# A change to a kernel

A Trainium2 kernel in raw Bass. Each change is traced through the code before it is run; then its result is given, and at the end why.

## The inputs

From the reference program:

~~~python
D_MODEL = 1024
BATCH = 1
SEQ = 512
DEPTH = 2
DEC_BATCH = 8
DEC_SEQ = 8
PAST_LEN = 1024
PAGE_SIZE = 128
HEAD_DIM = 64
N_HEADS_FOX = D_MODEL // (2 * HEAD_DIM)
N_HEADS_DIFF = D_MODEL // (4 * HEAD_DIM)
DIFF_VDIM = 2 * HEAD_DIM
FOX_WIDTH = N_HEADS_FOX * HEAD_DIM
DIFF_QK_WIDTH = N_HEADS_DIFF * 2 * HEAD_DIM
DIFF_V_WIDTH = N_HEADS_DIFF * DIFF_VDIM
L0_KV_WIDTH = FOX_WIDTH + DIFF_QK_WIDTH
N_HEADS_DSA = D_MODEL // HEAD_DIM
N_KV_DSA = N_HEADS_DSA // 4
IDX_HEADS = 4
IDX_DIM = 64
TOPK_MAX = 256
D_FF = ((8 * D_MODEL + 3 * 256 - 1) // (3 * 256)) * 256
ROPE_THETA = 10000.0
Q_BLOCK = 128
LAMBDA_INIT = 0.8 - 0.6 * math.exp(-0.3 * 0)
FORGET_BIAS_CENTER = 2.0
EPS = 1e-6
L0_WIDTHS = (FOX_WIDTH, FOX_WIDTH, FOX_WIDTH, N_HEADS_FOX, DIFF_QK_WIDTH, DIFF_QK_WIDTH, DIFF_V_WIDTH)
L1_WIDTHS = (N_HEADS_DSA * HEAD_DIM, N_KV_DSA * HEAD_DIM, N_KV_DSA * HEAD_DIM, IDX_HEADS * IDX_DIM, IDX_DIM, IDX_HEADS)
kernel_name = 'hybrid_fox_diff_dsa_step'
~~~

The reference program's inputs, by name, type and shape:

~~~text
x_prompt: float32 [1, 512, 1024]
x_sample: float32 [8, 8, 1024]
cache_l0_k: float32 [80, 128, 1024]
cache_l0_v: float32 [80, 128, 1024]
cache_l0_logf: float32 [80, 128, 8]
cache_l1_k: float32 [80, 128, 4, 64]
cache_l1_v: float32 [80, 128, 4, 64]
cache_l1_kidx: float32 [80, 128, 64]
page_table: int32 [8, 8]
attn_norm0: float32 [1024]
w_in0: float32 [1024, 3080]
b_f0: float32 [8]
qn_fox0: float32 [64]
kn_fox0: float32 [64]
qn_diff0: float32 [64]
kn_diff0: float32 [64]
lam_q1_0: float32 [64]
lam_k1_0: float32 [64]
lam_q2_0: float32 [64]
lam_k2_0: float32 [64]
subln0: float32 [128]
w_out0: float32 [1024, 1024]
ffn_norm0: float32 [1024]
w_gate0: float32 [1024, 2816]
w_up0: float32 [1024, 2816]
w_down0: float32 [2816, 1024]
attn_norm1: float32 [1024]
w_in1: float32 [1024, 1860]
qn_dsa1: float32 [64]
kn_dsa1: float32 [64]
w_out1: float32 [1024, 1024]
ffn_norm1: float32 [1024]
w_gate1: float32 [1024, 2816]
w_up1: float32 [1024, 2816]
w_down1: float32 [2816, 1024]
~~~

## The kernel

This version passes the check below. Parts that the changes do not touch are left out, as marked.

~~~python
from contextlib import ExitStack
import math
import numpy as np
import concourse.bass as bass
from concourse import mybir
P = 128
D_MODEL, SEQ, DEC_BATCH, DEC_SEQ = 1024, 512, 8, 8
PAST_LEN, PAGE_SIZE, HEAD_DIM = 1024, 128, 64
N_PAGES = PAST_LEN // PAGE_SIZE
SAMP = DEC_BATCH * DEC_SEQ
TOK = SEQ + SAMP
WIDE = TOK + SAMP
PT = SEQ // P
NT = PT + 1
KC = D_MODEL // P
D_FF = ((8 * D_MODEL + 3 * 256 - 1) // (3 * 256)) * 256
FC = D_FF // P
HALF = HEAD_DIM // 2
FOX = D_MODEL // (2 * HEAD_DIM)
# ... lines 20 to 23 left out
KEYS = PAST_LEN + DEC_SEQ
BANK = 512
# ... lines 26 to 33 left out
AX = mybir.AxisListType.X
# ... lines 35 to 38 left out
ds = bass.ds
# ... lines 40 to 42 left out
    shape = list(ap.shape)
# ... lines 44 to 46 left out
    cols, at = [], {}
# ... lines 48 to 51 left out
        at[name] = (sum(c.shape[1] for c in cols), a.shape[1])
# ... lines 53 to 82 left out
class Steps:
    def __init__(self, eng, sem, before=0):
        self.eng, self.sem, self.before, self.n = eng, sem, before, 0
    def ok(self, ins):
        self.n += 1
        return ins.then_inc(self.sem, 1)
    def wait(self):
        self.eng.wait_ge(self.sem, self.before + self.n)
# ... lines 91 to 95 left out
        self.K, self.tiles, self.issued, self.counts, self.landed = K, [], 0, [0, 0], []
# ... lines 97 to 134 left out
    def ready(self, eng, n, more=0):
# ... lines 136 to 164 left out
        self.nc, self.K, self.gain, self.rows_ready, self.banks = nc, K, gain, rows_ready, banks
        names = ("squared", "mean_ok", "rstd_ok", "scaled", "turned", "out_act", "out_dve", "gain_in")
        self.S = {x: K.sem(f"{tag}_{x}") for x in names}
        sb = lambda name, shape: mem.enter_context(nc.sbuf_tensor(f"{tag}_{name}", shape, F32))
# ... lines 169 to 226 left out
        for u, src, hi, _, _ in self.pieces(t):
# ... lines 228 to 230 left out
        for u, src, hi, lo, below in self.pieces(t):
# ... lines 232 to 237 left out
    rows_in = [K.sem(f"rows_landed_{t}") for t in range(NT)]
    const, small = K.sem("const_landed"), K.sem("small_landed")
# ... lines 240 to 253 left out
        block = mem.enter_context(nc.Block())
# ... lines 255 to 270 left out
        def _(act):
            for t in range(NT):
                norm.square_of(act, t)
            norm.out_hi(act, 0)
            norm.out_hi(act, 1)
            W.hi(act, 0)
            for t in range(2, NT):
                norm.out_hi(act, t)
        @block.gpsimd
        def _(pool):
            pool.wait_ge(const, 16)
            for t in range(NT):
                norm.root_of(pool, t)
# ... lines 284 to 295 left out
            dve.tensor_copy(K.ident_bf[:, :], K.c("ident"))
# ... lines 297 to 299 left out
        def _(pe):
            pe.wait_ge(const, 16)
            for t in range(NT):
                norm.turn(pe, t)
# ... lines 304 to 318 left out
def project(nc, K, parts, tag, side=None):
    names = ("multiplied", "squared", "mean_ok", "rstd_ok", "gained", "psum_free", "roped", "scaled", "turned",
             "tables", "turned_out", "copied", "chain", "copies_stored", "passed", "lower_out", "whole")
    S = {n: K.sem(f"{tag}_{n}") for n in names}
# ... lines 323 to 360 left out
        for n, _ in p.tiles[:-1]:
# ... lines 362 to 366 left out
        for n, _ in p.tiles[:-1] if t == 0 else p.tiles[-1:] if t == NT - 1 else ():
# ... lines 368 to 376 left out
    with ExitStack() as mem:
        sb = lambda name, shape: mem.enter_context(nc.sbuf_tensor(f"{tag}_{name}", shape, F32))
# ... lines 379 to 398 left out
        block = mem.enter_context(nc.Block())
# ... lines 400 to 405 left out
        def _(sp):
            tiles = [n for p in parts for n, _ in p.tiles]
            for i, n in enumerate(tiles):
                W.load_up_to(sp, n + 2)
                if gates is not None:
                    gates.sync(sp, i)
            if gates is not None:
                gates.end_sync(sp)
# ... lines 414 to 539 left out
        def _(dve):
            s = Steps(dve, S["chain"])
# ... lines 542 to 603 left out
            def rotate(i, src):
# ... lines 605 to 621 left out
                if p.heads == 5 * HEAD_DIM:
                    for e in range(2):
                        at, other = (p.heads - HEAD_DIM + x * HALF for x in (e, 1 - e))
# ... lines 625 to 664 left out
class ForgetGates:
    CUTS = (0, 2 * P, TOK)
    def __init__(self, nc, K, mem, rows):
        self.nc, self.K, self.rows = nc, K, rows
# ... lines 669 to 671 left out
        self.S = {n: K.sem("gates_" + n) for n in names}
        self.S["pages_in"] = nc.alloc_semaphore(name="gates_pages_in")
        sb = lambda name, shape, dt=F32: mem.enter_context(nc.sbuf_tensor("gates_" + name, shape, dt))
        self.w_hi, self.w_lo = sb("w_hi", [P, KC, FOX], F32R), sb("w_lo", [P, KC, FOX], F32R)
        self.low, self.e = sb("low", [P, NT, FOX]), sb("e", [P, NT, FOX])
        pages = sb("pages", [P, PAGE_SIZE * FOX])
# ... lines 678 to 684 left out
        bank = K.ps[:, 5, :]
# ... lines 686 to 691 left out
    def tensor(self, pe, slot):
        K, S = self.K, self.S
# ... lines 694 to 704 left out
        if slot == 4:
            pe.wait_ge(S["copied"], 2)
            for t in range(NT):
                n, half = rows_of(t), int(t * P >= self.CUTS[1])
                at = t * P - self.CUTS[half]
# ... lines 710 to 728 left out
        K, S = self.K, self.S
# ... lines 730 to 745 left out
        K = self.K
# ... lines 747 to 753 left out
        K, S = self.K, self.S
        s = self.chain = Steps(dve, S["chain"])
# ... lines 756 to 768 left out
        K, S, s = self.K, self.S, self.chain
# ... lines 770 to 823 left out
        K, S, scr = self.K, self.S, self.K.fox_rows
# ... lines 825 to 839 left out
def prompt_attention(nc, K, tag, q_at, k_at, v_at, gates, mask, mixed, sample_top=None, early_keys=None, retired=(), prompt_top=None):
    names = ("scored", "shifted", "exped", "summed", "scaled", "blended", "turned_0", "turned_1", "out_0", "out_1",
             "weighed", "read_out", "finished", "chain")
    S = {n: K.sem(f"{tag}_{n}") for n in names}
# ... lines 844 to 849 left out
    with ExitStack() as mem:
        sb = lambda name, shape: mem.enter_context(nc.sbuf_tensor(f"{tag}_{name}", shape, F32))
        probs = sb("probs", [P, 3, 2, SEQ])
        probs_t = sb("probs_t", [P, 3, 2, SEQ])
        minus, total, scale = (sb(x, [P, 2 * n]) for x in ("minus", "total", "scale"))
        block = mem.enter_context(nc.Block())
        O, R = K.ps[:, 6, :], K.ps[:, 7, :]
# ... lines 857 to 861 left out
        def _(pe):
            def scores(u):
# ... lines 864 to 892 left out
            def weigh(u):
# ... lines 894 to 923 left out
        def _(act):
            def exps(u):
# ... lines 926 to 930 left out
                for i in range(2):
                    act.activation(keys_of(u, i), K.ps[:, 2 * (u % 2) + i, 0:width(u)], ACT.Exp,
                                   bias=minus[:, 2 * u + i:2 * u + i + 1],
                                   accum_out=total[:, 2 * u + i:2 * u + i + 1]).then_inc(S["exped"], 1)
# ... lines 935 to 943 left out
            def finish(u):
                p, qt = units[u]
                if qt == PT - 1:
                    act.wait_ge(S["weighed"], u + 1)
                    act.activation(K.att[:, p, 0:SEQ], O, ACT.Copy)\
                       .then_inc(S["finished"] if mixed(p) else S["read_out"], 1)
# ... lines 950 to 958 left out
            def _(pool):
                for lo, hi in number_runs(retired):
                    pool.sem_clear(range(lo, hi))
                for u, (p, _) in enumerate(units):
                    if mixed(p):
                        pool.wait_ge(S["exped"], 2 * u + 1)
                        pool.wait_ge(S["summed"], u + 1)
                        pool.tensor_scalar(keys_of(u, 0), keys_of(u, 0), scale[:, 2 * u:2 * u + 1], None, ALU.mult)\
                            .then_inc(S["scaled"], 1)
        @block.vector
        def _(dve):
            s = Steps(dve, S["chain"])
# ... lines 971 to 978 left out
            def sums(u):
                dve.wait_ge(S["exped"], 2 * u + 2)
                dve.reciprocal(scale[:, 2 * u:2 * u + 2], total[:, 2 * u:2 * u + 2]).then_inc(S["summed"], 1)
                if mixed(units[u][0]):
                    dve.wait_ge(S["summed"], u + 1)
                    s.ok(dve.tensor_scalar(scale[:, 2 * u + 1:2 * u + 2], scale[:, 2 * u + 1:2 * u + 2],
                                           K.minus_lam[:, 0:1], None, ALU.mult))
# ... lines 986 to 991 left out
            def finish(u):
                p, qt = units[u]
                if not mixed(p) and qt == PT - 1:
                    dve.wait_ge(S["read_out"], n_plain[u + 1] // PT)
                    dve.wait_ge(S["weighed"], u + 1)
                    dve.tensor_tensor(K.att[:, p, 0:SEQ], K.att[:, p, 0:SEQ], R, ALU.mult).then_inc(S["finished"], 1)
# ... lines 998 to 1010 left out
        def _(sp):
            if early_keys is not None:
                early_keys.load(sp)
            if sample_top is not None:
                sample_top.store(sp)
class EarlyKeys:
    def __init__(self, K, tag, cache_k, first_at):
        self.K, self.cache_k = K, cache_k
        self.k_in = [K.sem(f"{tag}_k_in_{j}") for j in range(N_PAGES)]
# ... lines 1020 to 1022 left out
        self.pages = [(K.kt0[:, :], raw)[j // 4][:, (j % 4) * width:(j % 4 + 1) * width] if first_at is None else
                      raw[:, first_at + j * width:first_at + (j + 1) * width] for j in range(N_PAGES)]
# ... lines 1025 to 1031 left out
        self.K, self.views, self.squares, self.banks = K, views, squares, banks
        names = ("squared", "summed", "mean_ok", "rstd_ok", "spread", "normed")
        self.S = {x: K.sem(f"{name}_{x}") for x in names}
        self.n = len(views)
        self.per = squares[0].shape[1] // P
        self.sums = sums[:, 0:self.n * self.per]
# ... lines 1038 to 1081 left out
def sample_attention(nc, K, tag, cache_k, cache_v, new_v, row_bias, bias_sel, width, chunks, fill_q, new_k, new_mask,
                     coef, out, early=None):
# ... lines 1084 to 1086 left out
    S = {n: K.sem(f"{tag}_{n}") for n in names}
    k_in = [K.sem(f"{tag}_k_in_{j}") for j in range(N_PAGES)] if early is None else early.k_in
    v_in = [K.sem(f"{tag}_v_in_{j}") for j in range(N_PAGES)]
# ... lines 1090 to 1093 left out
    rows4 = [slice(32 * i, 32 * i + 32) for i in range(4)]
    group_chunks = [(2 * i, 2 * i + 1) if chunks == KC else (i // 2,) for i in range(4)]
    vw = width // 4
    with ExitStack() as mem:
        sb = lambda name, shape: mem.enter_context(nc.sbuf_tensor(f"{tag}_{name}", shape, F32))
        kslot = sb("kslot", [P, N_PAGES, width])
        vslot = sb("vslot", [P, N_PAGES, width])
        kt = [half.rearrange("p (c n) -> p c n", n=BANK)[:, 0:chunks, :] for half in (K.kt0[:, :], K.w_raw.rearrange("p a n -> p (a n)"))]
        qz = sb("qz", [P, chunks, P])
        vnew = sb("vnew", [DEC_SEQ, width])
        bias = mem.enter_context(nc.sbuf_tensor(f"{tag}_bias", [DEC_SEQ, KEYS], bias_sel.dtype))
        knew = sb("knew", [P, chunks, DEC_SEQ])
        snew = sb("snew", [P, DEC_SEQ])
        probs = sb("probs", [P, KEYS])
        pt = sb("pt", [P, N_PAGES, P])
        ptn = sb("ptn", [DEC_SEQ, P])
        st = sb("st", [P, 10])
        o_sb = sb("o_sb", [P, max(vw, P)])
# ... lines 1112 to 1121 left out
        block = mem.enter_context(nc.Block())
        SC, NEWS, NEWT, O = K.ps[:, 2:4, :], K.ps[:, 4, 0:DEC_SEQ], K.ps[0:DEC_SEQ, 4, P:2 * P], K.ps[:, 7, 0:vw]
        OT = K.ps[:, 4, 2 * P:4 * P].rearrange("p (x n) -> p x n", x=2)
# ... lines 1125 to 1130 left out
        def _(sp):
# ... lines 1132 to 1134 left out
            def load_k(b, ids, pages_of):
                for j in pages_of:
                    i = [n for n, (pages, _) in enumerate(units) if j in pages][-1]
                    sp.wait_ge(S["turned_dve"] if i % 2 else S["turned_act"], b * half_units + i // 2 + 1)
                    sp.dma_start(kslot[:, j, :], cache_k[ds(ids[j], 1), :, :].rearrange("a k d -> (a k) d"))\
                      .then_inc(k_in[j], 16)
# ... lines 1141 to 1143 left out
            def load_v(b, ids, pages_of):
                if pages_of[0] == 0:
                    sp.wait_ge(S["weighed"], b + 1)
                    sp.dma_start(vnew[:, :], new_v(b)).then_inc(S["new_v_in"], 16)
                    if is_first(b) and early.kt_elsewhere:
                        sp.wait_ge(S["scored"], 4)
                for j in pages_of:
                    sp.dma_start(vslot[:, j, :], cache_v[ds(ids[j], 1), :, :].rearrange("a k d -> (a k) d"))\
                      .then_inc(v_in[j], 16)
            ids = page_ids(0)
# ... lines 1154 to 1156 left out
            for b in range(LAST):
# ... lines 1158 to 1163 left out
                ids = next_ids
            load_v(LAST, ids, range(N_PAGES))
        @block.tensor
        def _(pe):
            def turn_k(b, which):
                for i in which:
                    pages, cs = units[i]
                    for j in pages:
                        pe.wait_ge(k_in[j], b * 16 + 16)
                    pe.wait_ge(S["kt_dve"] if i % 2 else S["kt_act"], b * half_units + i // 2 + 1)
                    for x, (j, c) in enumerate((j, c) for c in cs for j in pages):
                        page = early.pages[j] if is_first(b) else kslot[:, j, :]
                        ins = pe.transpose(K.ps[:, i % 2, x * P:(x + 1) * P], page[:, c * P:(c + 1) * P], K.c("ident"))
                    ins.then_inc(S["turned_dve"] if i % 2 else S["turned_act"], 1)
            def score_groups(dst, bias_row, keys_at):
                pe.matmul(dst, bias_sel, bias_row, start=True, stop=True)
                for x in range(len(group_chunks[0])):
                    for i in range(4):
                        c = group_chunks[i][x]
                        ins = pe.matmul(dst[rows4[i], :], qz[:, c, rows4[i]], keys_at(c), start=False,
                                        stop=True, skip_group_check=True)
                ins.then_inc(S["scored"], 1)
            def scores(b):
                pe.wait_ge(S["q_ok"], b + 1)
                pe.wait_ge(S["bias_in"], b * 16 + 16)
                for g in range(2):
                    pe.wait_ge(S["kt_act"], (b * 2 + g + 1) * (half_units // 2) + 1)
                    pe.wait_ge(S["kt_dve"], (b * 2 + g + 1) * (half_units // 2) + 1)
                    if g == 1:
                        pe.wait_ge(S["o_read"], b + 1)
                    score_groups(SC[:, g, :], bias[:, g * BANK:(g + 1) * BANK], lambda c: (kt_first if is_first(b) else kt)[g][:, c, :])
                score_groups(NEWS, bias[:, PAST_LEN:KEYS], lambda c: knew[:, c, :])
            def turn_probs(b):
                for g in range(2):
                    pe.wait_ge(S["exped"], b * 3 + (1, 3)[g])
                    for j in range(4):
                        ins = pe.transpose(K.ps[:, 5 + g, j * P:(j + 1) * P],
                                           probs[:, (4 * g + j) * P:(4 * g + j + 1) * P], K.c("ident"))
                    if g == 1:
                        ins = pe.transpose(NEWT, probs[:, PAST_LEN:KEYS], K.c("ident"))
                    ins.then_inc(S["pt_turned"], 1)
            def weigh(b):
                pe.wait_ge(S["new_v_in"], b * 16 + 16)
                pe.wait_ge(S["o_copied"], b + 1)
                pe.wait_ge(S["pt_act"], b + 1)
                pe.wait_ge(S["pt_dve"], b + 1)
                for j in range(N_PAGES):
                    pe.wait_ge(v_in[j], b * 16 + 16)
# ... lines 1212 to 1217 left out
                ins.then_inc(S["weighed"], 1)
            def turn_o(b):
                pe.wait_ge(S["o_copied"], b + 2)
                for x in range(0, vw, P):
                    ins = pe.transpose(OT[:, x // P, :], o_sb[:, x:x + P], K.c("ident"))
                ins.then_inc(S["o_turned"], 1)
            pe.sem_inc(S["turned_act"], half_units)
            pe.sem_inc(S["turned_dve"], half_units)
            pe.sem_inc(S["weighed"], 1)
            pe.sem_inc(S["scored"], 1)
            pe.sem_inc(S["o_read"], 1)
# ... lines 1229 to 1248 left out
        def kt_out(eng, i, b):
            pages, cs = units[i]
            g = pages[0] // 4
            eng.wait_ge(S["turned_dve"] if i % 2 else S["turned_act"], (b + 1) * half_units + i // 2 + 1)
            j0 = pages[0] % 4
            dst = (kt_first if is_first(b) else kt)[g][:, cs[0]:cs[-1] + 1, j0 * P:(j0 + len(pages)) * P]
            src = K.ps[:, i % 2, :].rearrange("p (c n) -> p c n", c=len(cs))
            if i % 2:
                eng.tensor_copy(dst, src).then_inc(S["kt_dve"], 1)
            else:
                eng.activation(dst, src, ACT.Copy).then_inc(S["kt_act"], 1)
        @block.scalar
        def _(act):
            if subln is not None:
                subln.square(act)
            act.sem_inc(S["kt_act"], 1)
# ... lines 1265 to 1268 left out
            def exps(b):
                act.wait_ge(S["shifted"], b + 1)
                for x, (c0, c1, src) in enumerate(((0, BANK, SC[:, 0, :]), (BANK, PAST_LEN, SC[:, 1, :]),
                                                   (PAST_LEN, KEYS, snew[:, :]))):
                    act.activation(probs[:, c0:c1], src, ACT.Exp, bias=st[:, 3:4], accum_out=st[:, 4 + x:5 + x])\
                       .then_inc(S["exped"], 1)
            def probs_out(b):
                act.wait_ge(S["pt_turned"], b * 2 + 1)
                act.activation(pt[:, 0:4, :], K.ps[:, 5, :].rearrange("p (j n) -> p j n", j=4), ACT.Copy)\
                   .then_inc(S["pt_act"], 1)
            keys(0, range(len(units)))
            with act.Fori(0, LAST) as b:
                act.wait_ge(S["scored"], b * 3 + 4)
# ... lines 1282 to 1290 left out
        def _(pool):
            if subln is not None:
                subln.root(pool)
        @block.vector
        def _(dve):
            s0 = Steps(dve, S["chain"])
            s0.ok(dve.memset(qz[:, :, :], 0.0))
            dve.memset(o_sb[:, :], 0.0)
            s0.wait()
            dve.sem_inc(S["kt_dve"], 1)
            dve.sem_inc(S["o_copied"], 1)
            STEPS = 7 + (0 if coef is None else 1)
            def queries(b):
                dve.tensor_copy(knew[:, :, :], new_k[:, :, ds(b * DEC_SEQ, DEC_SEQ)])
                fill_q(dve, qz, b, S["q_ok"])
# ... lines 1306 to 1309 left out
            def shift(b, s):
                for g in range(2):
                    dve.wait_ge(S["scored"], b * 3 + 2 + g)
                    s.ok(dve.tensor_reduce(st[:, g:g + 1], SC[:, g, :], AX, ALU.max))
                dve.wait_ge(S["scored"], b * 3 + 4)
                if new_mask is None:
                    s.ok(dve.tensor_copy(snew[:, :], NEWS))
                else:
                    s.ok(dve.tensor_tensor(snew[:, :], NEWS, new_mask, ALU.add))
                s.wait()
                s.ok(dve.tensor_reduce(st[:, 2:3], snew[:, :], AX, ALU.max))
                s.wait()
                dve.tensor_reduce(st[:, 3:4], st[:, 0:3], AX, ALU.max, negate=True).then_inc(S["shifted"], 1)
            def weights(b, s):
                dve.wait_ge(S["exped"], b * 3 + 3)
                s.ok(dve.tensor_reduce(st[:, 7:8], st[:, 4:7], AX, ALU.add))
                s.wait()
                s.ok(dve.reciprocal(st[:, 8:9], st[:, 7:8]))
                s.wait()
                if coef is not None:
                    s.ok(dve.tensor_scalar(st[:, 9:10], st[:, 8:9], coef, None, ALU.mult))
                    s.wait()
            def probs_out(b, s):
                dve.wait_ge(S["pt_turned"], b * 2 + 2)
                s.ok(dve.tensor_copy(ptn[:, :], NEWT))
                assert s.n == STEPS
                dve.tensor_copy(pt[:, 4:8, :], K.ps[:, 6, :].rearrange("p (j n) -> p j n", j=4))\
                   .then_inc(S["pt_dve"], 1)
                s.wait()
            def o_out(b):
                dve.wait_ge(S["weighed"], b + 2)
                dve.tensor_scalar(o_sb[:, 0:vw], O, st[:, 8:9] if coef is None else st[:, 9:10], None, ALU.mult)\
                   .then_inc(S["o_copied"], 1)
            def finish(b):
                dve.wait_ge(S["o_turned"], b + 1)
                out(dve, OT, b).then_inc(S["o_read"], 1)
            queries(0)
            keys(0, range(half_units))
            if subln is not None:
                subln.mean(dve)
            keys(0, range(half_units, len(units)))
            if subln is not None:
                subln.apply(dve)
            with dve.Fori(0, LAST) as b:
                s = Steps(dve, S["chain"], b * STEPS + 1)
                shift(b, s)
                keys(b + 1, stretch[0][:4])
                weights(b, s)
                keys(b + 1, stretch[0][4:])
                probs_out(b, s)
                queries(b + 1)
                keys(b + 1, stretch[1])
                o_out(b)
                keys(b + 1, stretch[2])
                finish(b)
                keys(b + 1, stretch[3])
            s = Steps(dve, S["chain"], LAST * STEPS + 1)
            shift(LAST, s)
            weights(LAST, s)
# ... lines 1369 to 1374 stand in the diff
    hi_ok, lo_ok = (K.sem(f"{tag}_{x}") for x in ("hi_ok", "lo_ok")) if split else (None, None)
    late, last_tile = W.take_late(), tiles[-1][-1][0]
    W.leave(last_tile + 2)
    n_passed = 0
    for half in range(2):
        for tile, _ in tiles[half][:-1]:
            n_passed += 1
            W.used[tile] = (passed, n_passed)
        W.used[tiles[half][-1][0]] = (multiplied, NT * (half + 1))
    def rows_ready(eng, t):
        eng.wait_ge(added, NT + t + 1)
    with ExitStack() as mem:
        norm = None if gain is None else NormToFeatures(nc, K, mem, gain, tag + "n", rows_ready, (2, 3, 4))
        heads = None
        if subln:
            square = mem.enter_context(nc.sbuf_tensor(f"{tag}_square", [P, DIFF * SAMP], F32))
            heads = HeadNorm(K, f"{tag}_heads", [K.att[:, 4:8, SEQ:TOK]], [square[:, :]], K.ps[:, 7, :],
                             [K.ps[:, 6, :]])
        block = mem.enter_context(nc.Block())
        @block.sync
        def _(sp):
            if norm is not None:
                norm.load_gain(sp)
            W.load_up_to(sp, last_tile + 3)
            if store is not None:
                for t in range(NT):
                    rows_ready(sp, t)
                    store(sp, t)
        @block.tensor
        def _(pe):
            for half in range(2):
                first, last = tiles[half][0][1][0], tiles[half][-1][1][-1]
                for tile, chunks in tiles[half]:
                    W.ready(pe, tile)
                    hi, lo = (x[:, 0:len(chunks) * BANK].rearrange("p (k n) -> p k n", n=BANK)
# ... lines 1410 to 1436 left out
        def _(act):
            if heads is not None:
                heads.square(act)
            if split:
                for c in range(KC):
                    act.activation(K.feat_hi[:, c, 0:SEQ], K.att[:, c, 0:SEQ], ACT.Copy).then_inc(hi_ok, 1)
                if heads is not None:
                    heads.done(act)
                act.activation(K.feat_hi[:, :, SEQ:TOK], K.att[:, :, SEQ:TOK], ACT.Copy).then_inc(hi_ok, 1)
# ... lines 1446 to 1458 left out
        def _(pool):
            if heads is not None:
                heads.root(pool)
            if norm is not None:
                for t in range(NT):
                    norm.root_of(pool, t)
        @block.vector
        def _(dve):
# ... lines 1467 to 1481 left out
            def add(item):
# ... lines 1483 to 1485 left out
                if t == PT:
                    dve.tensor_tensor(dst, dst, K.ps[0:SAMP, item % 8, :], ALU.add).then_inc(upper, 1)
                    dve.wait_ge(upper, half + 1)
                    dve.tensor_tensor(dst, dst, K.ps[SAMP:2 * SAMP, item % 8, :], ALU.add).then_inc(added, 1)
                else:
                    dve.tensor_tensor(dst, dst, K.ps[:, item % 8, :], ALU.add).then_inc(added, 1)
# ... lines 1492 to 1511 left out
def gate_up(nc, K, tag, act_hi, act_lo, first, n_chunks, pages=None):
    S = {n: K.sem(f"{tag}_{n}") for n in ("multiplied", "silu_ok", "up_ok", "hi_ok", "chunk_ok")}
# ... lines 1514 to 1521 left out
    with ExitStack() as mem:
        silu = mem.enter_context(nc.sbuf_tensor(f"{tag}_silu", [P, 2, 2, H], F32))
        prod = mem.enter_context(nc.sbuf_tensor(f"{tag}_prod", [P, 2, 2, H], F32))
        block = mem.enter_context(nc.Block())
# ... lines 1526 to 1531 left out
        def at(buf, n, stride, first, count):
# ... lines 1533 to 1537 left out
        def _(sp):
            if pages is not None:
                total = DEC_BATCH * N_PAGES
                for n in range(n_chunks):
                    W.load_up_to(sp, first + n + 2)
                    pages.load(sp, total * n // n_chunks, total * (n + 1) // n_chunks)
            W.load_up_to(sp, first + n_chunks + 2)
# ... lines 1545 to 1561 left out
        def _(act):
            def step(n, x, i):
# ... lines 1564 to 1572 left out
                act.activation(at(act_hi, n, WIDE, 0, TOK), flat(x), ACT.Copy).then_inc(S["hi_ok"], 1)
# ... lines 1574 to 1601 left out
class SampleTop:
    HALVES = 2 * (K_SAMPLE // 8)
    def __init__(self, nc, K, mem):
        self.K = K
        self.scores = mem.enter_context(nc.sbuf_tensor("sample_scores", [SAMP, KEYS], F32))
# ... lines 1607 to 1624 left out
        self.K = K
# ... lines 1626 to 1628 left out
        K = self.K
# ... lines 1630 to 1633 left out
class PromptTop:
    ROUNDS = K_PROMPT // 8
    WITH_SCORES = 5
    def __init__(self, nc, K, mem):
        self.K = K
        self.prompt = mem.enter_context(nc.sbuf_tensor("select_prompt", [P, 3, SEQ], F32))
        self.best = mem.enter_context(nc.sbuf_tensor("select_best", [P, 3, 8], F32))
        self.views = [self.prompt[:, qt - 1, 0:(qt + 1) * P] for qt in range(1, PT)]
        self.chain, self.mask_ok = K.sem("select_chain"), K.sem("select_mask_ok")
# ... lines 1643 to 1647 left out
        for _ in range(count):
# ... lines 1649 to 1664 left out
    def masks(self, dve):
        K = self.K
# ... lines 1667 to 1672 left out
def score_keys(nc, K, top, sample_top, kidx_pages):
    names = ("kidx_turned", "kt_ok", "p_scored", "p_relu", "p_ok", "s_scored", "s_relu", "s_mixed", "chain",
             "weights_in", "weights_out", "q_ok", "mix_ok")
    S = {n: K.sem("scores_" + n) for n in names}
    GROUP = 4
    with ExitStack() as mem:
        sb = lambda name, shape: mem.enter_context(nc.sbuf_tensor("scores_" + name, shape, F32))
        relu = sb("relu", [P, 4, SEQ])
        kt = sb("kt", [P, DEC_BATCH, 4, P])
# ... lines 1682 to 1685 left out
        block = mem.enter_context(nc.Block())
        p_units = [(qt, h) for qt in range(1, PT) for h in range(IDXH)]
        U = len(p_units)
        NEWS, NEWO = K.ps[:, 0, 0:DEC_SEQ], K.ps[0:32, 3, 0:DEC_SEQ]
        @block.sync
        def _(sp):
            sp.dma_start(K.idx_weights, K.wi[0:SAMP, PT, :]).then_inc(S["weights_out"], 16)
            sp.wait_ge(S["weights_out"], 16)
            by = K.idx_weights.rearrange("(g b q) h -> b h q g", g=2, b=GROUP)
            with nc.allow_non_contiguous_dma(reason="256 words"):
                for b in range(GROUP):
                    for h in range(IDXH):
                        at = 32 * b + DEC_SEQ * h
                        sp.dma_start(wt[at:at + DEC_SEQ, :], by[b, h]).then_inc(S["weights_in"], 16)
        @block.tensor
        def _(pe):
# ... lines 1702 to 1715 left out
            def scores(g):
# ... lines 1717 to 1773 left out
        def _(dve):
            s = Steps(dve, S["chain"])
            for half in range(2):
                for par in range(2):
                    src = K.qi[par * HEAD_DIM:(par + 1) * HEAD_DIM, :, SEQ:TOK].rearrange(
# ... lines 1779 to 1782 left out
            dve.sem_inc(S["q_ok"], 1)
            for u, (qt, h) in enumerate(p_units):
                w = (qt + 1) * P
                dst, src, wh = top.prompt[:, qt - 1, 0:w], relu[:, u % 4, 0:w], K.wi[:, qt, h:h + 1]
                dve.wait_ge(S["p_relu"], u + 1)
                if h == 0:
                    dve.tensor_scalar(dst, src, wh, None, ALU.mult).then_inc(S["p_ok"], 1)
# ... lines 1790 to 1795 left out
            for qt in range(1, PT):
                at = top.prompt[:, qt - 1, qt * P:(qt + 1) * P]
# ... lines 1798 to 1802 left out
            def rows(g):
                dve.wait_ge(S["s_mixed"], g + 1)
                now = slice(32 * g, 32 * g + 32)
# ... lines 1806 to 1811 left out
            s.wait()
            top.s.wait()
class Results:
    def __init__(self, K):
        self.K, self.done = K, K.sem("results_stored")
    def store(self, sp, t):
        K = self.K
        dst = K.y_prompt[0, t * P:(t + 1) * P, :] if t < PT else K.y_sample.rearrange("b t d -> (b t) d")
# ... lines 1820 to 1822 left out
def two_layers(nc, K):
# ... lines 1824 to 1844 left out
    def tok_rows(prompt, sample, c0, c1):
        def at(t):
# ... lines 1847 to 1864 left out
    with ExitStack() as layer:
        sb = lambda mem, name, shape: mem.enter_context(nc.sbuf_tensor(name, shape, F32))
        qs, ks = sb(layer, "qs0", [P, KC, SAMP]), sb(layer, "ks0", [P, KC, SAMP])
        K.logf = sb(layer, "logf", [P, NT, FOX])
        with ExitStack() as pr:
# ... lines 1870 to 1897 left out
            early = EarlyKeys(K, "s0", K.cache_l0_k, None)
# ... lines 1899 to 1904 left out
        def fill_q0(dve, qz, b, ok):
# ... lines 1906 to 1911 left out
            ins.then_inc(ok, 1)
        def out0_fn(dve, OT, b):
            now = ds(b * DEC_SEQ + SEQ, DEC_SEQ)
# ... lines 1915 to 1930 left out
    with second as layer:
        sb = lambda mem, name, shape: mem.enter_context(nc.sbuf_tensor(name, shape, F32))
        qs, ks = sb(layer, "qs1", [P, KC, SAMP]), sb(layer, "ks1", [P, 2, SAMP])
        vs = sb(layer, "vs1", [SAMP, 256])
        with ExitStack() as pr:
# ... lines 1936 to 1942 left out
            parts = [Part(l1["idx"], 324, 320, None, True,
# ... lines 1944 to 1947 left out
                          copies=[(slice(320, 324), lambda t: K.wi[0:rows_of(t), t, :], None, None,
                                   lambda dve, dst, src, s: dve.tensor_scalar(dst, src, SCALE * IDXH ** -0.5, None,
                                                                              ALU.mult))]),
                     Part(l1["kv"], 512, 256, 5, True,
                          stores=[(slice(0, 256), tok_rows(K.p_l1_k, K.s_l1_k, 0, 256))],
                          turns=[(plain(j), to(kp, ks, j), 1.0) for j in range(2)],
                          copies=[(slice(256, 512), lambda t: vp[:, t, :] if t < PT else vs[:, :],
                                   tok_rows(K.p_l1_v, K.s_l1_v, 0, 256), tok_rows(K.p_l1_v, K.s_l1_v, 0, 256), None)])]
# ... lines 1956 to 1959 left out
            project(nc, K, parts[:1], "pi")
            score_keys(nc, K, top, sample_top, kidx_pages)
            project(nc, K, parts[1:], "p1", side=top)
            early = EarlyKeys(K, "s1", K.cache_l1_k.rearrange("n k g d -> n k (g d)"), 2 * BANK)
            prompt_attention(
                nc, K, "a1", q_at=lambda p, i, qt: qp[half_rows(i), p, qt * P:(qt + 1) * P],
                k_at=lambda p, i: kp[half_rows(i), p // 4, :],
                v_at=lambda p, i, j: vp[:, j, (p // 4 * 2 + i) * HEAD_DIM:(p // 4 * 2 + i + 1) * HEAD_DIM],
                gates=False, mask=K.mask, mixed=lambda p: False, sample_top=sample_top, prompt_top=top, early_keys=early)
        def fill_q1(dve, qz, b, ok):
            for half in range(2):
                rows = slice(half * HEAD_DIM, (half + 1) * HEAD_DIM)
                for g in range(2):
                    col = (8 * g + 4 * half) * DEC_SEQ
                    dst = qz[rows, g, col:col + 4 * DEC_SEQ].rearrange("p (r q) -> p r q", r=4)
                    ins = dve.tensor_copy(dst, qs[rows, 4 * g:4 * g + 4, ds(b * DEC_SEQ, DEC_SEQ)])
            ins.then_inc(ok, 1)
        def out1_fn(dve, OT, b):
            o = OT[0:HEAD_DIM, 0, :].rearrange("p (g a r q) -> p g a r q", g=2, a=2, r=4)
            now = ds(b * DEC_SEQ + SEQ, DEC_SEQ)
            for half in range(2):
# ... lines 1981 to 1991 stand in the diff
    runs = []
    for n in sorted(h.num for h in sems):
        if runs and runs[-1][1] == n:
            runs[-1][1] = n + 1
        else:
            runs.append([n, n + 1])
    return runs
def renew_semaphores(nc, K):
    runs = number_runs(K.phase_sems)
    with nc.Block() as block:
        @block.gpsimd
        def _(pool):
            for lo, hi in runs:
                pool.sem_clear(range(lo, hi))
    for h in K.phase_sems:
        nc.release_semaphore(h)
    K.phase_sems = []
def build(nc, ins, outs, const_in):
    with ExitStack() as ctx:
        sb = lambda name, shape, dt=F32: ctx.enter_context(nc.sbuf_tensor(name, shape, dt))
        K = Kernel()
        K.x_prompt, K.x_sample, K.cache_l0_k = ins["x_prompt"], ins["x_sample"], ins["cache_l0_k"]
        K.cache_l0_v, K.cache_l0_logf, K.cache_l1_k = ins["cache_l0_v"], ins["cache_l0_logf"], ins["cache_l1_k"]
        K.cache_l1_v, K.cache_l1_kidx, K.page_table = ins["cache_l1_v"], ins["cache_l1_kidx"], ins["page_table"]
        K.b_f0, K.subln0, K.w_in0 = ins["b_f0"], ins["subln0"], ins["w_in0"]
        K.w_out0, K.w_gate0, K.w_up0 = ins["w_out0"], ins["w_gate0"], ins["w_up0"]
        K.w_down0, K.w_in1, K.w_out1 = ins["w_down0"], ins["w_in1"], ins["w_out1"]
        K.w_gate1, K.w_up1, K.w_down1 = ins["w_gate1"], ins["w_up1"], ins["w_down1"]
        flat = lambda x: x.rearrange("b t d -> (b t) d")
        heads_flat = lambda x: x.rearrange("b t g d -> (b t) (g d)")
        K.y_prompt, K.y_sample = outs["y_prompt"], outs["y_sample"]
        K.p_l0_k, K.p_l0_v, K.p_l0_logf = flat(outs["p_l0_k"]), flat(outs["p_l0_v"]), flat(outs["p_l0_logf"])
        K.p_l1_kidx, K.s_l0_k, K.s_l0_v = flat(outs["p_l1_kidx"]), flat(outs["s_l0_k"]), flat(outs["s_l0_v"])
        K.s_l0_logf, K.s_l1_kidx = flat(outs["s_l0_logf"]), flat(outs["s_l1_kidx"])
        K.p_l1_k, K.p_l1_v, K.s_l1_k = heads_flat(outs["p_l1_k"]), heads_flat(outs["p_l1_v"]), heads_flat(outs["s_l1_k"])
        K.s_l1_v = heads_flat(outs["s_l1_v"])
        K.phase_sems = []
        def sem(name):
            handle = nc.alloc_semaphore(name=name)
            K.phase_sems.append(handle)
            return handle
        K.sem = sem
        K.const_in = const_in
        K.head_gains = [ins[n] for n in ("qn_fox0", "kn_fox0", "qn_diff0", "kn_diff0", "qn_dsa1", "kn_dsa1")]
        K.norm_gains = [ins[n] for n in ("attn_norm0", "ffn_norm0", "attn_norm1", "ffn_norm1")]
        K.lam_vecs = [ins[n] for n in ("lam_q1_0", "lam_k1_0", "lam_q2_0", "lam_k2_0")]
        scratch = lambda name, shape: nc.dram_tensor(name, shape, F32, kind="Internal").ap()
        K.fox_rows = scratch("fox_rows", (DEC_BATCH, FOX, KEYS))
        K.mask_rows = nc.dram_tensor("mask_rows", (DEC_BATCH, DEC_SEQ, KEYS), BF16, kind="Internal").ap()
        K.idx_weights = scratch("idx_weights", (SAMP, IDXH))
        K.ps = ctx.enter_context(nc.psum_tensor("ps", [P, 8, BANK], F32))
        K.resid = sb("resid", [P, NT, D_MODEL])
        feat_hi_at = nc.sbuf_base
        K.feat_hi = sb("feat_hi", [P, KC, WIDE], F32R)
        feat_lo_at = nc.sbuf_base
        K.feat_lo = sb("feat_lo", [P, KC, TOK], F32R)
        K.att = nc.alloc_sbuf_tensor_at("att", [P, KC, TOK], F32, offset=feat_lo_at)
        K.mask = nc.alloc_sbuf_tensor_at("mask", [P, PT, SEQ], BF16, offset=feat_hi_at)
        K.sample_mask = nc.alloc_sbuf_tensor_at("sample_mask", [SAMP, KEYS], BF16, offset=feat_hi_at + 4 * SEQ * 2)
        K.query_bf = nc.alloc_sbuf_tensor_at("query_bf", [DEC_SEQ, P], BF16, offset=feat_hi_at + 16 * SEQ * 2)
        K.kt0 = nc.alloc_sbuf_tensor_at("kt0", [P, 2 * Weights.SIZE], F32, offset=feat_hi_at)
# ... lines 2053 to 2094 left out
~~~

## The check

Each version is built for the chip and then run in the instruction-level simulator with its race detector on. The run must end, and the outputs must be finite and agree with the reference within bounds. A version can fail by a data race, a semaphore race, a deadlock, NaN or inf, wrong values, a read of memory that it has not written, or a refusal by the build. The simulator fills memory that was never written with NaN and refuses most reads of bytes that still belong to an earlier tile. The race detector takes semaphore waits and drains, with what follows from them, as order. Queue order serves between TensorE's matmuls and transposes, except in the row-tile case below; on another engine it does not order a compute instruction's write after an earlier compute instruction's read, whatever the distance. It also counts as data races, when nothing orders them, two engines on one PSUM bank and 32-partition quadrant, reads included; two matmuls from different row tiles of one tiling mode into one bank and quadrant; and two Pool instructions in which different Q7 cores both read or both write the same 16 partitions, the cores being counted from each operand's start partition. A wait on an engine's compute instruction covers its earlier compute instructions. Most reads of SBUF or PSUM bytes last written under another tensor's name are refused, padding included.

## Change 1, to the kernel above

~~~diff
--- before.py
+++ after.py
@@ -1369,6 +1369,256 @@
             probs_out(LAST, s)
             o_out(LAST)
             finish(LAST)
+def selected_attention(nc, K, cache_k, cache_v, new_v, fill_q, new_k, out, early):
+    names = ("rows_in", "q_ok", "k_turned", "kt_act", "kt_dve", "scored", "shifted", "exped", "sum_ok", "pt_turned",
+             "pt_act", "pt_dve", "weighed", "o_copied", "o_turned", "o_read", "chain", "zeroed")
+    S = {n: K.sem("s1_" + n) for n in names}
+    k_in = [early.k_in, [K.sem(f"s1_k_in_1_{j}") for j in range(N_PAGES)]]
+    v_in = [[K.sem(f"s1_v_in_{s}_{h}") for h in range(2)] for s in range(2)]
+    WIDTH, CHUNKS, UNITS = 256, 2, N_PAGES // 2
+    VW = WIDTH // 4
+    rows4 = [slice(32 * i, 32 * i + 32) for i in range(4)]
+    with ExitStack() as mem:
+        sb = lambda name, shape, dt=F32: mem.enter_context(nc.sbuf_tensor(f"s1_{name}", shape, dt))
+        kslot, vslot = (sb(x, [P, 2, N_PAGES, WIDTH]) for x in ("kslot", "vslot"))
+        kt = K.kt0[:, 0:2 * 2 * CHUNKS * BANK].rearrange("p (s g c n) -> p s g c n", s=2, g=2, c=CHUNKS)
+        qz, knew = sb("qz", [P, 2, CHUNKS, P]), sb("knew", [P, 2, CHUNKS, DEC_SEQ])
+        vnew = sb("vnew", [DEC_SEQ, DEC_BATCH, WIDTH])
+        masks = sb("masks", [DEC_SEQ, DEC_BATCH, KEYS], BF16)
+        snew, st = sb("snew", [P, 2, DEC_SEQ]), sb("st", [P, 2, 9])
+        probs, pt, ptn = sb("probs", [P, KEYS]), sb("pt", [P, N_PAGES, P]), sb("ptn", [DEC_SEQ, P])
+        o_sb = sb("o_sb", [P, VW])
+        block = mem.enter_context(nc.Block())
+        small = K.ps[:, 7, :]
+        O, NEWT = small[:, 0:VW], small[0:DEC_SEQ, P:2 * P]
+        OT = small[:, 2 * P:3 * P].rearrange("p (x n) -> p x n", x=1)
+        B = DEC_BATCH
+        def scores_of(b):
+            return K.ps[:, 2 + 2 * (b % 2):4 + 2 * (b % 2), :]
+        def news_of(b):
+            at = VW + DEC_SEQ * (b % 2)
+            return small[:, at:at + DEC_SEQ]
+        def page_of(b, j):
+            return early.pages[j] if b == 0 else kslot[:, b % 2, j, :]
+        @block.sync
+        def _(sp):
+            def ids(b):
+                return [sp.value_load(K.pages[0:1, n:n + 1], min_val=0, max_val=cache_k.shape[0] - 1)
+                        for n in range(b * N_PAGES, (b + 1) * N_PAGES)]
+            def load_k(b, pages):
+                for j in range(N_PAGES):
+                    if b >= 2:
+                        sp.wait_ge(S["k_turned"], UNITS * (b - 2) + j // 2 + 1)
+                    sp.dma_start(kslot[:, b % 2, j, :], cache_k[ds(pages[j], 1), :, :].rearrange("a k d -> (a k) d"))\
+                      .then_inc(k_in[b % 2][j], 16)
+            def load_v(b, pages):
+                if b >= 2:
+                    sp.wait_ge(S["weighed"], b - 1)
+                for j in range(N_PAGES):
+                    sp.dma_start(vslot[:, b % 2, j, :], cache_v[ds(pages[j], 1), :, :].rearrange("a k d -> (a k) d"))\
+                      .then_inc(v_in[b % 2][j // 4], 16)
+            sp.dma_start(masks[:, :, :], K.mask_rows.rearrange("b q k -> q b k")).then_inc(S["rows_in"], 16)
+            sp.dma_start(vnew[:, :, :], new_v.rearrange("(b q) d -> q b d", b=B)).then_inc(S["rows_in"], 16)
+            now = ids(1)
+            load_k(1, now)
+            load_v(0, ids(0))
+            load_v(1, now)
+            for b in range(2, B):
+                now = ids(b)
+                load_k(b, now)
+                load_v(b, now)
+        @block.tensor
+        def _(pe):
+            def turn_k(b, i):
+                u = UNITS * b + i
+                for j in (2 * i, 2 * i + 1):
+                    pe.wait_ge(k_in[b % 2][j], 16 * (b // 2 + 1))
+                if u >= 2:
+                    pe.wait_ge(S["kt_dve"] if i % 2 else S["kt_act"], u // 2)
+                for x, (c, j) in enumerate((c, j) for c in range(CHUNKS) for j in (2 * i, 2 * i + 1)):
+                    ins = pe.transpose(K.ps[:, i % 2, x * P:(x + 1) * P], page_of(b, j)[:, c * P:(c + 1) * P], K.c("ident"))
+                ins.then_inc(S["k_turned"], 1)
+            def score_groups(b, dst, mask_row, keys_at):
+                pe.matmul(dst, K.query_bf[:, :], mask_row, start=True, stop=True)
+                for i in range(4):
+                    ins = pe.matmul(dst[rows4[i], :], qz[:, b % 2, i // 2, rows4[i]], keys_at(i // 2), start=False,
+                                    stop=True, skip_group_check=True)
+                ins.then_inc(S["scored"], 1)
+            def scores(b):
+                pe.wait_ge(S["q_ok"], b + 1)
+                if b == 0:
+                    pe.wait_ge(S["rows_in"], 32)
+                if b >= 2:
+                    pe.wait_ge(S["exped"], 3 * (b - 1))
+                for g in range(2):
+                    pe.wait_ge(S["kt_act"], 2 * b + g + 1)
+                    pe.wait_ge(S["kt_dve"], 2 * b + g + 1)
+                    score_groups(b, scores_of(b)[:, g, :], masks[:, b, g * BANK:(g + 1) * BANK], lambda c: kt[:, b % 2, g, c, :])
+                score_groups(b, news_of(b), masks[:, b, PAST_LEN:KEYS], lambda c: knew[:, b % 2, c, :])
+            def turn_probs(b, g):
+                pe.wait_ge(S["exped"], 3 * b + (1, 3)[g])
+                if g == 1:
+                    pe.wait_ge(S["pt_act"], b + 1)
+                elif b:
+                    pe.wait_ge(S["pt_dve"], b)
+                for j in range(4):
+                    ins = pe.transpose(K.ps[:, 6, j * P:(j + 1) * P], probs[:, (4 * g + j) * P:(4 * g + j + 1) * P],
+                                       K.c("ident"))
+                if g == 1:
+                    ins = pe.transpose(NEWT, probs[:, PAST_LEN:KEYS], K.c("ident"))
+                ins.then_inc(S["pt_turned"], 1)
+            def weigh(b):
+                if b:
+                    pe.wait_ge(S["o_copied"], b)
+                pe.wait_ge(S["pt_act"], b + 1)
+                for j in range(N_PAGES):
+                    if j % 4 == 0:
+                        pe.wait_ge(v_in[b % 2][j // 4], 64 * (b // 2 + 1))
+                    if j == 4:
+                        pe.wait_ge(S["pt_dve"], b + 1)
+                    for i in range(4):
+                        pe.matmul(O[rows4[i], :], pt[:, j, rows4[i]], vslot[:, b % 2, j, i * VW:(i + 1) * VW],
+                                  start=(j == 0), stop=False)
+                for i in range(4):
+                    ins = pe.matmul(O[rows4[i], :], ptn[:, rows4[i]], vnew[:, b, i * VW:(i + 1) * VW],
+                                    start=False, stop=True)
+                ins.then_inc(S["weighed"], 1)
+            def turn_o(b):
+                pe.wait_ge(S["o_copied"], b + 1)
+                if b:
+                    pe.wait_ge(S["o_read"], b)
+                pe.transpose(OT[0:VW, 0, :], o_sb[:, :], K.c("ident")).then_inc(S["o_turned"], 1)
+            for i in range(UNITS):
+                turn_k(0, i)
+            scores(0)
+            for i in range(UNITS):
+                turn_k(1, i)
+            for b in range(B):
+                if b + 1 < B:
+                    scores(b + 1)
+                if b:
+                    turn_o(b - 1)
+                if b + 2 < B:
+                    turn_k(b + 2, 0)
+                    turn_k(b + 2, 1)
+                turn_probs(b, 0)
+                if b + 2 < B:
+                    turn_k(b + 2, 2)
+                turn_probs(b, 1)
+                if b + 2 < B:
+                    turn_k(b + 2, 3)
+                weigh(b)
+            turn_o(B - 1)
+        def kt_out(eng, b, i):
+            u = UNITS * b + i
+            eng.wait_ge(S["k_turned"], u + 1)
+            if b >= 2:
+                eng.wait_ge(S["scored"], 3 * (b - 1))
+            dst = kt[:, b % 2, i // 2, :, (i % 2) * 2 * P:(i % 2 + 1) * 2 * P]
+            src = K.ps[:, i % 2, :].rearrange("p (c n) -> p c n", c=CHUNKS)
+            if i % 2:
+                eng.tensor_copy(dst, src).then_inc(S["kt_dve"], 1)
+            else:
+                eng.activation(dst, src, ACT.Copy).then_inc(S["kt_act"], 1)
+        @block.scalar
+        def _(act):
+            def exp(b, x):
+                if x == 0:
+                    act.wait_ge(S["shifted"], b + 1)
+                    if b >= 2:
+                        act.wait_ge(S["sum_ok"], b - 1)
+                if b:
+                    act.wait_ge(S["pt_turned"], 2 * b - (x == 0))
+                c0, c1, src = ((0, BANK, scores_of(b)[:, 0, :]), (BANK, PAST_LEN, scores_of(b)[:, 1, :]),
+                               (PAST_LEN, KEYS, snew[:, b % 2, :]))[x]
+                act.activation(probs[:, c0:c1], src, ACT.Exp, bias=st[:, b % 2, 3:4],
+                               accum_out=st[:, b % 2, 4 + x:5 + x]).then_inc(S["exped"], 1)
+            def probs_out(b):
+                act.wait_ge(S["pt_turned"], 2 * b + 1)
+                if b:
+                    act.wait_ge(S["weighed"], b)
+                act.activation(pt[:, 0:4, :], K.ps[:, 6, :].rearrange("p (j n) -> p j n", j=4), ACT.Copy)\
+                   .then_inc(S["pt_act"], 1)
+            for b in range(2):
+                kt_out(act, b, 0)
+                kt_out(act, b, 2)
+            for x in range(3):
+                exp(0, x)
+            for b in range(B):
+                if b + 2 < B:
+                    kt_out(act, b + 2, 0)
+                probs_out(b)
+                if b + 1 < B:
+                    exp(b + 1, 0)
+                if b + 2 < B:
+                    kt_out(act, b + 2, 2)
+                if b + 1 < B:
+                    exp(b + 1, 1)
+                    exp(b + 1, 2)
+        @block.vector
+        def _(dve):
+            s = Steps(dve, S["chain"])
+            def queries(b):
+                if b >= 2:
+                    dve.wait_ge(S["scored"], 3 * (b - 1))
+                dve.tensor_copy(knew[:, b % 2, :, :], new_k[:, :, b * DEC_SEQ:(b + 1) * DEC_SEQ])
+                fill_q(dve, qz[:, b % 2, :, :], b, S["q_ok"])
+            def shift(b):
+                at = st[:, b % 2, :]
+                for g in range(2):
+                    dve.wait_ge(S["scored"], 3 * b + 1 + g)
+                    s.ok(dve.tensor_reduce(at[:, g:g + 1], scores_of(b)[:, g, :], AX, ALU.max))
+                dve.wait_ge(S["scored"], 3 * b + 3)
+                s.ok(dve.tensor_copy(snew[:, b % 2, :], news_of(b)))
+                s.wait()
+                s.ok(dve.tensor_reduce(at[:, 2:3], snew[:, b % 2, :], AX, ALU.max))
+                s.wait()
+                dve.tensor_reduce(at[:, 3:4], at[:, 0:3], AX, ALU.max, negate=True).then_inc(S["shifted"], 1)
+            def sums(b):
+                at = st[:, b % 2, :]
+                dve.wait_ge(S["exped"], 3 * b + 3)
+                s.ok(dve.tensor_reduce(at[:, 7:8], at[:, 4:7], AX, ALU.add))
+                s.wait()
+                dve.reciprocal(at[:, 8:9], at[:, 7:8]).then_inc(S["sum_ok"], 1)
+            def probs_out(b):
+                dve.wait_ge(S["pt_turned"], 2 * b + 2)
+                if b:
+                    dve.wait_ge(S["weighed"], b)
+                s.ok(dve.tensor_copy(ptn[:, :], NEWT))
+                s.wait()
+                dve.tensor_copy(pt[:, 4:8, :], K.ps[:, 6, :].rearrange("p (j n) -> p j n", j=4)).then_inc(S["pt_dve"], 1)
+            def o_out(b):
+                dve.wait_ge(S["weighed"], b + 1)
+                dve.wait_ge(S["sum_ok"], b + 1)
+                if b:
+                    dve.wait_ge(S["o_turned"], b)
+                dve.tensor_scalar(o_sb[:, :], O, st[:, b % 2, 8:9], None, ALU.mult).then_inc(S["o_copied"], 1)
+            def finish(b):
+                dve.wait_ge(S["o_turned"], b + 1)
+                out(dve, OT, b).then_inc(S["o_read"], 1)
+            dve.memset(qz[:, :, :, :], 0.0).then_inc(S["zeroed"], 1)
+            dve.wait_ge(S["zeroed"], 1)
+            queries(0)
+            kt_out(dve, 0, 1)
+            kt_out(dve, 0, 3)
+            queries(1)
+            shift(0)
+            kt_out(dve, 1, 1)
+            kt_out(dve, 1, 3)
+            for b in range(B):
+                sums(b)
+                if b + 1 < B:
+                    shift(b + 1)
+                if b:
+                    finish(b - 1)
+                if b + 2 < B:
+                    kt_out(dve, b + 2, 1)
+                    queries(b + 2)
+                probs_out(b)
+                if b + 2 < B:
+                    kt_out(dve, b + 2, 3)
+                o_out(b)
+            finish(B - 1)
 def add_product(nc, K, tag, lhs_at, tiles, split=False, gain=None, store=None, subln=False):
     W = K.weights
     multiplied, added, passed, upper = (K.sem(f"{tag}_{x}") for x in ("multiplied", "added", "passed", "upper_added"))
@@ -1981,11 +2231,9 @@
                 ins = dve.tensor_copy(K.att[half * HEAD_DIM:(half + 1) * HEAD_DIM, :, now]
                                       .rearrange("p (g r) q -> p g r q", g=2), o[:, :, half, :, :])
             return ins
-        sample_attention(
-            nc, K, "s1", K.cache_l1_k.rearrange("n k g d -> n k (g d)"), K.cache_l1_v.rearrange("n k g d -> n k (g d)"),
-            lambda b: K.s_l1_v[ds(b * DEC_SEQ, DEC_SEQ), :],
-            lambda b: K.mask_rows[ds(b, 1), :, :].rearrange("a q k -> (a q) k"), K.query_bf[:, :], 256, 2, fill_q1,
-            ks, None, None, out1_fn, early)
+        selected_attention(
+            nc, K, K.cache_l1_k.rearrange("n k g d -> n k (g d)"), K.cache_l1_v.rearrange("n k g d -> n k (g d)"),
+            K.s_l1_v, fill_q1, ks, out1_fn, early)
     add_product(nc, K, "o1", lambda c, t: feat_lhs(K, c, t), out1, split=True, gain=3)
     ffn("f1", ffn1, store=Results(K).store)
 def number_runs(sems):
~~~

### Trace

1. Hunk by hunk.
- Hunk 1 adds `selected_attention`. It brings 18 `s1_` semaphores plus `k_in`/`v_in`, doubled `kslot`/`vslot`/`qz`/`knew`/`snew`/`st`, and `kt` as four sections of `K.kt0`. PSUM use: banks 0-1 for turned keys, banks 2-5 for scores by parity of b, bank 6 for turned probabilities, and bank 7 for O (columns 0-63), news (64-79), NEWT (128-255) and OT (256-383).
- Hunk 2 calls it in layer 1 in place of `sample_attention`.

2. Does `kt` fit beside the other overlays? It takes 2\*2\*2\*512 = 4096 words, or 16384 bytes from `feat_hi_at`. `query_bf` starts at 16\*SEQ\*2 = 16384, so they touch without overlap. `mask` and `sample_mask` below it are not read here. The mask rows come from DRAM, as the old call's row lambda did. The early pages start at `2 * BANK` of `raw`, whose definition is left out.

3. Space per partition: kslot 16 KiB, vslot 16, masks 16.1, vnew 8, probs 4.0, pt 4, qz 2, and about 1 for the rest, which makes about 67 KiB. With width 1024, layer 0's `sample_attention` takes 32+32 KiB for its slots alone beside long-lived tensors. Space raises no doubt.

4. Key loads. `load_k(1)` fills parity 1, and b=0 reads `early.pages`. For b=2, page 0 waits `k_turned >= 1` and increments `k_in[0][0]` to 32. `turn_k(2,0)` waits 16\*(1+1) = 32. For b=3, `k_turned >= 5` covers unit (1,0), and `k_in[1]` goes from 16 to 32. Each count sits on one page with one load in flight, so no increment can stand in for another. Values: four DMAs per half make 64. `load_v(2)` waits `weighed >= 1`, and `weigh(2)` waits 128. At b=7 that is 256, which four loads meet.

5. Banks 0 and 1. `turn_k(0,2)`, u=2, waits `kt_act >= 1`. `turn_k(0,3)`, u=3, waits `kt_dve >= 1`. `turn_k(2,1)`, u=9, waits `kt_dve >= 4`, the count of `kt_out(1,3)`. Even units are read by ACT and odd ones by DVE, each on its own bank. These are ordered.

6. Could it deadlock? First trip: ACT drains (0,0), (0,2), (1,0), (1,2), then exp(0). DVE does queries(0), (0,1), (0,3), queries(1), shift(0), (1,1), (1,3). PE's `scores(1)` needs `kt_dve >= 4`, which follows shift(0), and that needs only `scored` 3. In loop 0, DVE sums(0) needs exped 3, shift(1) needs scored 6, and kt_out(2,1) needs k_turned 10. PE reaches (2,1) without new DVE work. `turn_probs(0,1)` needs pt_act 1. ACT reaches that after kt_out(2,0). `turn_k(2,3)` needs `kt_dve >= 5`, DVE's (2,1). `weigh(0)` needs pt_dve 1, after pt_turned 2. All of these are met. The last trip drops the look-ahead units and ends with `turn_o(7)` and `finish(7)`, which match.

7. Score banks. `scores(2)` waits `exped >= 3`, so exp(0), and through `shifted` the DVE reads of banks 2-3, are over. ACT exp reads only after the DVE reductions. Bank 6: turn_probs(b,1) waits pt_act b+1, and turn_probs(b+1,0) waits pt_dve b+1. Both hold.

8. Accumulation in bank 7. A `start=True` for news clears written-bits for the whole bank in its quadrants, as the Trainium skill's PSUM page says. Each `weigh` and each score group runs unbroken on PE, so no open sum is cut. Data already finished is not erased, so values survive.

9. Bank 7 between engines: is every PE write ordered against every DVE read? The same page says a collision goes by bank and quadrant, disjoint columns included. PE writes news, NEWT, O and OT there. DVE reads all four. `scores(1)` writes news(1) against shift(0)'s read of news(0): its wait `kt_dve >= 3` names kt_out(1,1), issued after shift(0), so that pair is ordered.

10. Next, `turn_probs(0,1)` writes NEWT, partitions 0-7 of bank 7. DVE's shift(1) does `s.ok(dve.tensor_copy(snew[:, b % 2, :], news_of(b)))`, reading bank 7 on all partitions. After `scores(1)`, PE's waits on ACT and DVE are kt_act 4 and kt_dve 4 for turn_k(2,0) and (2,1), exped 1, kt_act 5, then exped 3 and pt_act 1. The DVE wait stops at kt_out(1,3), before sums(0) and shift(1). exp(0) depends only on shift(0), and ACT's probs_out(0) on pt_turned 1. `exp(1,0)`, which does need shift(1), comes after probs_out(0) on ACT. Nothing puts shift(1)'s copy before the NEWT write. In reverse, shift(1) waits only `scored >= 6`, issued before that write. The pair is unordered in quadrant 0.

11. Does a later pair also lack order? Loop 1 opens with `scores(2)`: waits q_ok 3, exped 3, kt_act 5 and 6, kt_dve 5 and 6. DVE's loop 0 ends with kt_out(2,3), which makes kt_dve 6, then `o_out(0)` reading O in bank 7. `o_copied` is waited for only in turn_o(0), after `scores(2)`. So news(2) is written on all four quadrants with O(0)'s read unordered. The same holds for scores(3) to scores(7).

12. A third pair: finish(b-1) reads OT, while turn_probs(b,1) writes NEWT with no wait on `o_read`. For b=1, turn_k(3,1) waits kt_dve 6, which is before finish(0). Also open.

13. Other operands: the bf16 mask row with the bf16 `query_bf` has K=8 on both sides. fp32 transposes go to fp32 PSUM, and GpSimd is unused. `vw` is 64, so `OT[0:64, 0, :]` fits `out1_fn`. `qz` is zeroed behind `zeroed`. The hidden part of `EarlyKeys` decides nothing here.

14. Weighing: space, key slots, counts and progress hold. Bank 7 is shared by four results with waits that protect columns, not the bank. The earliest fault is the NEWT write of turn_probs(0,1) against shift(1)'s read of news(1). The pair news(2) against o_out(0) follows. Neither depends on an unseen line, and a detector that works from order finds them on any timing. The forecast is a PSUM bank race.

Verdict before the run: it fails with a data race (chance of passing: 4 in 100).

### Result

The version failed with a data race.

~~~text
PsumBankConflict: PSUM bank conflict (core 0): PE WRITE(ps) and the earlier DVE READ(ps) both use PSUM bank 7, partitions 0-31, and nothing orders them: the earlier instruction is DVE instruction #1284 and engine PE is only synchronized with DVE instructions through #1279.
Prior Instruction I-14604 : DVE TensorCopy wait:S[s1_scored]>=6 out=[dt.float32@s1_snew_set+8:[[16, 128], [1, 8]]] in=[dt.float32@ps_set+3656:[[4096, 128], [1, 8]]]  update:S[s1_chain]++1
Current Instruction I-13720 :  PE Matmult out=[dt.float32@ps_set+3712:[[4096, 8], [1, 128]]] in=[dt.float32@const_set:[[1923, 128], [1, 128]], dt.float32@s1_probs_set+1024:[[1032, 128], [1, 8]]] start_tensor_calc=True stop_tensor_calc=True is_transpose=True tile_size=(128, 32) tile_position=(0, 0)  update:S[s1_pt_turned]++1
  Fi
~~~

## Trying a fix

Step 10 found it. DVE #1284 reads `ps` offset 3656 = 7*512+72, `news_of(1)`; PE writes offset 3712, column 128, `NEWT`, known only through DVE #1279. Bank 7's every PE write must await the preceding DVE read, including steps 11 and 12's pairs and `weigh`'s early O writes.

~~~diff
--- before.py
+++ after.py
@@ -1451,4 +1451,5 @@
                 if b >= 2:
                     pe.wait_ge(S["exped"], 3 * (b - 1))
+                    pe.wait_ge(S["o_copied"], b - 1)
                 for g in range(2):
                     pe.wait_ge(S["kt_act"], 2 * b + g + 1)
@@ -1460,4 +1461,6 @@
                 if g == 1:
                     pe.wait_ge(S["pt_act"], b + 1)
+                    if b:
+                        pe.wait_ge(S["o_read"], b)
                 elif b:
                     pe.wait_ge(S["pt_dve"], b)
@@ -1472,9 +1475,8 @@
                     pe.wait_ge(S["o_copied"], b)
                 pe.wait_ge(S["pt_act"], b + 1)
+                pe.wait_ge(S["pt_dve"], b + 1)
                 for j in range(N_PAGES):
                     if j % 4 == 0:
                         pe.wait_ge(v_in[b % 2][j // 4], 64 * (b // 2 + 1))
-                    if j == 4:
-                        pe.wait_ge(S["pt_dve"], b + 1)
                     for i in range(4):
                         pe.matmul(O[rows4[i], :], pt[:, j, rows4[i]], vslot[:, b % 2, j, i * VW:(i + 1) * VW],
@@ -1497,4 +1499,5 @@
                 if b + 1 < B:
                     scores(b + 1)
+                    pe.wait_ge(S["shifted"], b + 2)
                 if b:
                     turn_o(b - 1)
~~~

PE writes news(b+1), OT(b-1), NEWT(b), O(b), and DVE reads them in that order. The waits on `o_copied`, `shifted`, `o_read` and `pt_dve` now put each read before the next write. Every awaited DVE step needs only PE work already issued, so no cycle appears; the last trip skips `shifted`. No space is added. A hidden fault in the left-out helpers or a later order fault remains the main risk. Chance of passing: 87 in 100.

The patched version passed the check.

The run confirms that the four added or moved waits bring the version through the check; it was not run on a chip. The patch cures the fault with real orderings, but gives up overlap. The `shifted` wait lasts past the news copy through two reductions and also holds back `turn_k` and `turn_probs(b, 0)`. `o_copied` holds both bank score groups, and `pt_dve` holds all of `weigh`. No hunk was tested alone.

## Why change 1 failed

The PSUM skill page gives the rule that decides the case: two engines on one bank and quadrant need an order, disjoint columns included. The replaced routine also shared a bank between NEWS and NEWT, but it had no scores of the next batch in flight: `scores(b + 1)` waits for the `q_ok` of `queries(b + 1)`, which DVE issues after its `probs_out(b, s)`. `exped` `b * 3 + 3` followed the current batch's only news read.

By the same page, an overlap on a chip raises `PSUM_COLLISION` and can corrupt the read. Whether the two overlap there was not tested.

The trace in hindsight. Step 10 decided it: it named the write, the read and quadrant 0 before the run.

No conclusion was contradicted by a run, but step 11's "only" is wrong: `weigh(b)` also waits `o_copied` b. `weigh(1)` does so after `scores(2)`, so the pair stays unordered.

In the patched version step 11's pairs are ordered by `o_copied` `b - 1` in `scores(b)`, and step 12's by `o_read` b. Neither was reported in a run.

The trace did not exhaust bank 7. `weigh(b)` wrote O for j below 4 before its `pt_dve` wait, while DVE could be reading NEWT; the patched version waits before the loop. `turn_o(b)` wrote OT with no wait on the news read of `shift(b + 2)`; there the `shifted` wait after each look-ahead `scores` supplies the order.

Step 3 rested on layer 0's width and on long-lived tensors in left-out lines. The build got as far as the race check, which settles the space doubt.

To carry over. When a pipelined rewrite packs several results into one PSUM bank and issues the next batch's scores early, list every other engine's access to that bank. For each PE write, find an order against each such access in the same 32-partition quadrants, whatever the columns: a wait before the write for the earlier accesses, and a wait on the write for the later ones.
